# A change to a kernel

A Trainium2 kernel in raw Bass. Each change is traced through the code before it is run; then its result is given, and at the end why.

## The inputs

From the reference program:

~~~python
D_MODEL = 1024
BATCH = 1
SEQ = 1024
DEPTH = 1
DEC_BATCH = 8
DEC_SEQ = 8
PAST_LEN = 4096
PAGE_SIZE = 128
MLA_HEADS = 8
NOPE_DIM = 64
ROPE_DIM = 32
V_DIM = 64
Q_LORA = 384
KV_LORA = 256
MLA_WIDTH = MLA_HEADS * V_DIM
MLA_SCALE = (NOPE_DIM + ROPE_DIM) ** -0.5
ROPE_THETA = 10000.0
Q_BLOCK = 128
CONV_DIM = D_MODEL // 2
CONV_WIDTH = 3
MEM_LEN = 256
X_HEADS = 4
X_HEAD_DIM = 128
X_WIDTH = X_HEADS * X_HEAD_DIM
X_SCALE = X_HEAD_DIM ** -0.5
N_BRANCH = 3
NORM_EPS = 1e-6
DEEPNORM_ALPHA = (2 * DEPTH) ** 0.25
DEEPNORM_BETA = (8 * DEPTH) ** -0.25
NEG_INF = -1e30
SPLIT_SIZES = (Q_LORA, KV_LORA, ROPE_DIM, MLA_WIDTH,
               CONV_DIM, CONV_DIM, CONV_DIM, CONV_DIM,
               X_WIDTH, X_WIDTH, N_BRANCH * D_MODEL)
IN_COLS = int(sum(SPLIT_SIZES))
SPLIT_POINTS = tuple(int(v) for v in np.cumsum(SPLIT_SIZES)[:-1])
kernel_name = "hybrid_mla_shortconv_memxattn_step"
~~~

The reference program's inputs, by name, type and shape:

~~~text
x_prompt: float32 [1, 1024, 1024]
x_sample: float32 [8, 8, 1024]
mem_prompt: float32 [1, 256, 1024]
cache_ckv: float32 [1, 320, 128, 256]
cache_kr: float32 [1, 320, 128, 32]
cache_conv: float32 [1, 8, 2, 512]
cache_mem_k: float32 [1, 8, 256, 4, 128]
cache_mem_v: float32 [1, 8, 256, 4, 128]
page_table: int32 [8, 32]
w_in: float32 [1, 1024, 7328]
q_norm_g: float32 [1, 384]
kv_norm_g: float32 [1, 256]
w_uq: float32 [1, 384, 768]
w_uk: float32 [1, 256, 8, 64]
w_uv: float32 [1, 256, 8, 64]
conv_w: float32 [1, 3, 512]
w_mk: float32 [1, 1024, 512]
w_mv: float32 [1, 1024, 512]
w_p_mla: float32 [1, 512, 1024]
w_p_conv: float32 [1, 512, 1024]
w_p_x: float32 [1, 512, 1024]
w_o: float32 [1, 1024, 1024]
ln_g: float32 [1, 1024]
ln_b: float32 [1, 1024]
~~~

## The kernel

This version passes the check below. Parts that the changes do not touch are left out, as marked.

~~~python
from contextlib import ExitStack
import numpy as np
import concourse.bass as bass
from concourse import mybir
F32 = mybir.dt.float32
F32R = mybir.dt.float32r
I32 = mybir.dt.int32
ALU = mybir.AluOpType
ACT = mybir.ActivationFunctionType
AX = mybir.AxisListType.X
P = 128
BANK = 512
# ... lines 13 to 15 left out
SEQ, DECB, DECS, MEM = 1024, 8, 8, 256
CONV_W = 3
NS = DECB * DECS
T = SEQ + NS
NPT = SEQ // P
NT = NPT + 1
PAST, PAGE = 4096, 128
NPAGES = PAST // PAGE
H, NOPE, ROPE, VD = 8, 64, 32, 64
QK = NOPE + ROPE
HALF = ROPE // 2
QL, KVL = 384, 256
QT, CT = QL // P, KVL // P
MLAW, CONVD, XH, XD = H * VD, D // 2, 4, 128
XW = XH * XD
LAT = QL + KVL + ROPE
# ... lines 32 to 35 left out
NEG = -1e30
# ... lines 37 to 47 left out
def rows(i):
    return P if i < NPT else NS
# ... lines 50 to 53 left out
        self.nc, self.at = nc, at
# ... lines 55 to 61 left out
def project_latents(nc, ps, a, k, at):
# ... lines 63 to 72 left out
    k["uq"], k["ukv"] = m("p2_uq", [P, QT, H * QK]), m("p2_kv", [P, 2, CT, H * VD])
# ... lines 74 to 81 left out
    assert w_at + 4 * (2 * QT * H * QK + 4 * CT * H * VD) <= w_at + 8 * KT * LAT
    m = Map(nc, w_at)
    k["uqh"], k["uql"] = m("p2_uqh", [P, QT, H * QK], F32R), m("p2_uql", [P, QT, H * QK], F32R)
    k["kvh"], k["kvl"] = m("p2_kvh", [P, 2, CT, H * VD], F32R), m("p2_kvl", [P, 2, CT, H * VD], F32R)
# ... lines 86 to 91 left out
    krt, krs = m("p2_krt", [P, NT, ROPE]), m("p2_krs", [P, NT, ROPE])
    k["kr"] = m("p2_kr", [P, NT, ROPE])
# ... lines 94 to 96 left out
    with ExitStack() as c:
# ... lines 98 to 112 left out
        def _(sp):
# ... lines 114 to 122 left out
            def x_dma(i):
# ... lines 124 to 126 left out
                sp.dma_start(xs[0:rows(i), i % 2, :], src).then_inc(x_in[i % 2], 16)
# ... lines 128 to 156 left out
        def _(pe):
            pe.wait_ge(consts, 16)
            def turn(i):
                r = rows(i)
# ... lines 161 to 168 left out
            def latents(i):
                r, b = rows(i), 4 + 2 * (i % 2)
                tok = slice(i * P, i * P + r)
# ... lines 172 to 194 left out
            for h in range(XH):
                for n, (t0, tn) in enumerate(PIECES):
# ... lines 197 to 199 left out
                    wc = slice(h * P, (h + 1) * P)
# ... lines 201 to 206 left out
        def _(act):
            def x_hi(i):
                r = rows(i)
# ... lines 210 to 216 left out
            def squares(i):
                r = rows(i)
# ... lines 219 to 256 left out
        def _(dve):
            dve.memset(k["ssq"][NS:P, NT - 1, :], 1.0).then_inc(zeroed, 2)
# ... lines 259 to 262 left out
            def x_lo(i):
                r = rows(i)
                dve.wait_ge(xh_done, i + 1)
                src = ps[:, 2 * (i % 2):2 * (i % 2) + 2, :].rearrange("p b (j w) -> p (b j) w", w=P)
                tok = slice(i * P, i * P + r)
# ... lines 268 to 274 left out
            for i in range(NT):
                r, b = rows(i), 4 + 2 * (i % 2)
# ... lines 277 to 282 left out
            for j, n in ((0, QL), (1, KVL)):
                last = dve.tensor_scalar(ms[:, :, j:j + 1], k["ssq"][:, :, j:j + 1], 1.0 / n, EPS, ALU.mult, ALU.add)
# ... lines 285 to 289 left out
            for i in range(NT):
                r = rows(i)
# ... lines 292 to 306 left out
            for tt, r in ((slice(0, NPT), P), (slice(NPT, NT), NS)):
                dve.tensor_tensor(krt[0:r, tt], raw[0:r, tt], k["cos"][0:r, tt], ALU.mult)
                dve.tensor_tensor(krs[0:r, tt, 0:HALF], raw[0:r, tt, HALF:ROPE], k["sin"][0:r, tt, 0:HALF], ALU.mult)
                dve.tensor_tensor(krs[0:r, tt, HALF:ROPE], raw[0:r, tt, 0:HALF], k["sin"][0:r, tt, HALF:ROPE],
                                  ALU.mult).then_inc(kr_step, 1)
            dve.wait_ge(kr_step, 2)
            dve.tensor_tensor(kr[:, 0:NPT], krt[:, 0:NPT], krs[:, 0:NPT], ALU.add)
            dve.tensor_tensor(kr[0:NS, NPT], krt[0:NS, NPT], krs[0:NS, NPT], ALU.add)
# ... lines 315 to 317 left out
            dve.tensor_copy(k["cn"][:, :], tok[0:NS, NPT, QL:QL + KVL])
        @block.gpsimd
        def _(pool):
            for u in range(NW):
                hi, lo, t = halves(u)
                pool.wait_ge(wh_done, u + 1)
                mine = slice(0, CUT if u < KT else XW)
# ... lines 325 to 331 left out
def make_qkv(nc, ps, a, k, at):
    uqh, uql, kvh, kvl, kr, tok = k["uqh"], k["uql"], k["kvh"], k["kvl"], k["kr"], k["tok"]
    assert at <= k["qkv_at"] - 4 * (2 * QT * H * QK + 4 * CT * H * VD)
    m = Map(nc, k["qkv_at"])
    ch, cl = m("p2_ch", [P, 2, QT + CT, P], F32R), m("p2_cl", [P, 2, QT + CT, P], F32R)
    m = Map(nc, k["qkv_low"])
    t1, t2 = m("p2_t1", [P, H, ROPE]), m("p2_t2", [P, H, ROPE])
    m = Map(nc, k["qkv_at"] + 2 * 4 * 2 * (QT + CT) * P)
# ... lines 340 to 342 left out
    k["split_at"] = k["qkv_at"] + 2 * 4 * 2 * (QT + CT) * P
# ... lines 344 to 346 left out
    with ExitStack() as c:
# ... lines 348 to 355 left out
        def head_ends(n):
            part = HEAD_PARTS[n]
            hi, lo = (qh, ql) if part < 2 else (kh, kl)
            cols = slice((part % 2) * BANK, (part % 2 + 1) * BANK)
            return ps[0:QK, (2, 3, 0, 1)[n], :], hi[:, 0, cols], lo[:, 0, cols]
        @block.sync
        def _(sp):
            sp.dma_start(a["new_ckv_p"][0, 0].rearrange("(t p) c -> p t c", p=P),
                         tok[:, 0:NPT, QL:QL + KVL]).then_inc(out, 16)
            sp.dma_start(a["new_ckv_s"][0].rearrange("b s c -> (b s) c"),
                         tok[0:NS, NPT, QL:QL + KVL]).then_inc(out, 16)
            sp.dma_start(a["new_kr_p"][0, 0].rearrange("(t p) c -> p t c", p=P), kr[:, 0:NPT, :]).then_inc(out, 16)
            sp.dma_start(a["new_kr_s"][0].rearrange("b s c -> (b s) c"), kr[0:NS, NPT, :]).then_inc(out, 16)
            sp.wait_ge(out, 64)
        @block.tensor
        def _(pe):
            def turn(p):
                i = order[p]
                r, s = rows(i), p % 2
# ... lines 375 to 377 left out
                for t in range(QT + CT):
                    at_ = (2 * s, t * P) if t < QT else (2 * s + 1, (t - QT) * P)
                    last = pe.transpose(ps[:, at_[0], at_[1]:at_[1] + r], tok[0:r, i, t * P:(t + 1) * P],
                                        k["ident"][0:r, 0:r])
                if i == NPT:
                    last = pe.transpose(ps[0:ROPE, 2 * s + 1, CT * P:CT * P + r], kr[0:r, i, :], k["ident"][0:r, 0:r])
                last.then_inc(turned, 1)
            def queries(p):
                r, s = rows(order[p]), p % 2
# ... lines 387 to 390 left out
                for half in range(2):
                    cols = slice(half * 4 * QK, (half + 1) * 4 * QK)
# ... lines 393 to 397 left out
            def latent_part(p, j, done, kept):
                if p > 1:
                    pe.wait_ge(kept, p - 1)
                for t in range(CT):
                    for n, (x, w) in enumerate(((ch, kvh), (ch, kvl), (cl, kvh))):
                        last = pe.matmul(ps[:, 6 + j, :], x[:, p % 2, QT + t, :], w[:, j, t, :],
                                         start=(t == 0 and n == 0), stop=(t == CT - 1 and n == 2))
# ... lines 405 to 434 left out
        def _(act):
            def hi(p):
                i = order[p]
                r, s = rows(i), p % 2
# ... lines 439 to 444 left out
                c1 = ps[:, 2 * s + 1, 0:CT * P].rearrange("p (t w) -> p t w", w=P)
                nc.scalar.activation(ch[:, s, 0:QT, 0:r], c0[:, :, 0:r], ACT.Copy)
                last = nc.scalar.activation(ch[:, s, QT:QT + CT, 0:r], c1[:, :, 0:r], ACT.Copy)
                if i == NPT:
                    nc.scalar.activation(k["cnT"][:, :, :], c1[:, :, 0:r], ACT.Copy)
                    last = nc.scalar.activation(k["krT"][:, :], ps[0:ROPE, 2 * s + 1, CT * P:CT * P + r], ACT.Copy)
                last.then_inc(ch_done, 1)
            def keep_q(p):
                i = order[p]
                r = rows(i)
                act.wait_ge(q_done, p + 1)
                for half in range(2):
                    cols = slice(half * 4 * QK, (half + 1) * 4 * QK)
# ... lines 458 to 489 left out
        def _(dve):
            def lo(p):
                r, s = rows(order[p]), p % 2
# ... lines 493 to 498 left out
                c1 = ps[:, 2 * s + 1, 0:CT * P].rearrange("p (t w) -> p t w", w=P)
                dve.tensor_tensor(cl[:, s, 0:QT, 0:r], c0[:, :, 0:r], f32(ch[:, s, 0:QT, 0:r]), ALU.subtract)
                last = dve.tensor_tensor(cl[:, s, QT:QT + CT, 0:r], c1[:, :, 0:r], f32(ch[:, s, QT:QT + CT, 0:r]),
                                         ALU.subtract)
                last.then_inc(cl_done, 1)
            def rope(p):
                i = order[p]
                r = rows(i)
# ... lines 507 to 509 left out
                qr = (k["q"][:, i, :] if i < NPT else k["q_s"][:, :]).rearrange("p (h n) -> p h n", n=QK)[:, :, NOPE:QK]
                cos = k["cos"][0:r, i, :].unsqueeze(1).broadcast_to([r, H, ROPE])
                sin = k["sin"][0:r, i, :].unsqueeze(1).broadcast_to([r, H, ROPE])
                dve.tensor_tensor(t1[0:r], qr, cos, ALU.mult)
                dve.tensor_tensor(t2[0:r, :, 0:HALF], qr[:, :, HALF:ROPE], sin[:, :, 0:HALF], ALU.mult)
                dve.tensor_tensor(t2[0:r, :, HALF:ROPE], qr[:, :, 0:HALF], sin[:, :, HALF:ROPE], ALU.mult).then_inc(q_rope, 1)
                dve.wait_ge(q_rope, 2 * p + 1)
                dve.tensor_tensor(qr, t1[0:r], t2[0:r], ALU.add).then_inc(q_rope, 1)
            def key_rope(i):
                dve.tensor_copy(k["k"][:, i, :, NOPE:QK], kr[:, i, :].unsqueeze(1).broadcast_to([P, H, ROPE])
# ... lines 520 to 537 left out
def prompt_attention(nc, ps, a, k, at):
# ... lines 539 to 543 left out
    PR, PT, LAG = 8, 4, 3
# ... lines 545 to 576 left out
        both = [(2 * m, 0), (2 * m, 1), (2 * m + 1, 0), (2 * m + 1, 1)]
        return both if m < j else [both[0], both[1], both[3]]
    with ExitStack() as c:
# ... lines 580 to 582 left out
        scored, maxed, exped, recd, normed = sem("scored"), sem("maxed"), sem("exped"), sem("recd"), sem("normed")
# ... lines 584 to 591 left out
        def turn_ends(item):
            _, n, part = item
            hi, lo = (qh, ql) if part < 2 else (kh, kl)
            cols = slice((part % 2) * BANK, (part % 2 + 1) * BANK)
# ... lines 596 to 606 left out
        def _(pe):
# ... lines 608 to 627 left out
            def scores(n):
                h, i = units[n]
                s, b = h % 2, 2 * (n % 2)
                if h and n % NPT == 0:
                    pe.wait_ge(lo_done, 4 * h - 1)
                elif h and n % NPT == 2:
                    pe.wait_ge(lo_done, 4 * h)
                if n >= 2:
                    pe.wait_ge(exped, n - 1)
                q = slice(i * P, (i + 1) * P)
                for ck in range(i // 4 + 1):
                    k0, kn = ck * BANK, min(BANK, (i + 1) * P - ck * BANK)
                    diag = ck == i // 4
                    for j, (x, w) in enumerate(((qh, kh), (qh, kl), (ql, kh))):
                        last = pe.matmul(ps[:, b + ck, 0:kn], x[:, s, q], w[:, s, k0:k0 + kn],
                                         start=(j == 0), stop=(j == 2 and not diag))
                    if diag:
                        last = pe.matmul(ps[:, b + ck, kn - P:kn], id_r[:, :], caus_r[:, :], start=False, stop=True)
                last.then_inc(scored, 1)
# ... lines 647 to 660 left out
            for g in range(NB + LAG):
                if g < NB:
                    scores(2 * g)
                if not pairs(g - LAG):
                    scores(2 * g + 1)
                    for item in turns(g):
                        turn(item)
                for x, pair in enumerate(pairs(g - LAG)):
                    for item in pair:
                        turn_probs(item)
                    if x == 0 and g < NB:
                        scores(2 * g + 1)
# ... lines 673 to 681 left out
        def _(act):
            def high(item):
                act.wait_ge(turned, place[item] + 1)
                if item[1] >= 2:
                    act.wait_ge(scored, (item[1] - 1) * NPT)
# ... lines 687 to 725 left out
        def _(dve):
# ... lines 727 to 737 left out
            def row_max(n):
                w, b = (units[n][1] + 1) * P, 2 * (n % 2)
                dve.wait_ge(scored, n + 1)
# ... lines 741 to 749 left out
            def join(g):
# ... lines 751 to 756 left out
                dve.tensor_tensor(out[:, q0:QB], ps[0:VD, 6 + g % 2, q0:QB], low[:, g % 2, q0:QB],
                                  ALU.add).then_inc(y_done, 1)
# ... lines 759 to 783 left out
G = NPAGES // 4
NG = DECB * G
LAG, NAT, RAWR, PRE = G + 2, G + 11, 8, 16
def decode_space(nc, k, at):
    e = {}
    m = Map(nc, at)
    e["qlat"], e["qrope"] = m("p5_qlat", [P, CT, H, NS]), m("p5_qrope", [P, H, NS])
    e["mask"] = m("p5_mask", [H * DECS, DECB, NS])
    e["pages"], e["rows"] = m("p5_pages", [P, DECB * NPAGES], I32), m("p5_rows", [P, NG], I32)
    e["row_in"] = m("p5_row_in", [P, 1])
    e["raw_r"] = m("p5_rawr", [P, RAWR, 4 * ROPE])
    e["end"] = k["top"] + 4 * QT * H * QK - 16 * NAT * KVL
    assert m.at <= e["end"]
    m = Map(nc, e["end"])
    e["raw_c"] = m("p5_rawc", [P, NAT, 4, KVL])
    e["raw_in"] = [k["sem"](f"p5_raw_in{j}") for j in range(NAT)]
    e["raw_r_in"] = [k["sem"](f"p5_raw_r_in{j}") for j in range(RAWR)]
    return e
def load_pages(sp, a, e, regs, n):
    s = n % NAT
# ... lines 804 to 809 left out
def gather_rotary(nc, a, e, n):
    rows_in = a["cache_kr"].rearrange("o n (p a) c -> (o n p) (a c)", a=4)
    nc.gpsimd.indirect_dma_start(e["raw_r"][:, n % RAWR, :], None, rows_in,
                                 bass.IndirectOffsetOnAxis(e["rows"][:, n:n + 1], 0),
                                 bounds_check=32 * a["cache_ckv"].shape[1] - 1).then_inc(e["raw_r_in"][n % RAWR], 16)
def cross_prompt(nc, ps, a, k, at, e):
# ... lines 816 to 821 left out
    kT = m("p4_kT", [P, XH, MEM])
    PR = 4
    pr, pt = m("p4_pr", [P, PR, MEM]), m("p4_pt", [P, 2, MT, BANK])
    wukT, qsT = m("p5_wukT", [NOPE, H, KVL]), m("p5_qsT", [NOPE, H, NS])
# ... lines 826 to 829 left out
    with ExitStack() as c:
# ... lines 831 to 836 left out
        k_turned, kt_done = sem("k_turned"), sem("kt_done")
        scored, maxed, exped, recd = sem("scored"), sem("maxed"), sem("exped"), sem("recd")
# ... lines 839 to 842 left out
        def _(sp):
# ... lines 844 to 847 left out
            sp.dma_start(e["mask"][:, :, :], a["new_mask"]).then_inc(got, 16)
# ... lines 849 to 858 left out
        def _(pe):
# ... lines 860 to 864 left out
            for h in range(H):
                last = pe.transpose(ps[0:QK, 4, h * NS:(h + 1) * NS], k["q_s"][:, h * QK:(h + 1) * QK],
                                    k["ident"][0:NS, 0:NS])
            last.then_inc(q_turned, 1)
            for t in range(CT):
# ... lines 870 to 873 left out
            for kind in range(2):
                if kind:
                    pe.wait_ge(q_kept, 1)
                    pe.wait_ge(uk_kept, 1)
                    for t in range(CT):
                        for h in range(H):
                            last = pe.matmul(ps[:, 7 - 3 * t, h * NS:(h + 1) * NS], wukT[:, h, t * P:(t + 1) * P],
# ... lines 881 to 895 left out
            pe.wait_ge(kt_done, 1)
            pe.wait_ge(kv_kept, 4)
            def scores(n):
                i, h = units[n]
                if n >= 3:
                    pe.wait_ge(exped, n - 2)
                pe.matmul(ps[:, n % 3, 0:MEM], k["qx"][:, h, i * P:(i + 1) * P], kT[:, h, :],
                          start=True, stop=True).then_inc(scored, 1)
# ... lines 904 to 921 left out
            for n in range(NU + 5):
                if n < NU:
                    scores(n)
# ... lines 925 to 960 left out
        def _(dve):
            dve.wait_ge(q_turned, 1)
            q = ps[:, 4, :].rearrange("p (h w) -> p h w", w=NS)
            dve.tensor_copy(qsT[:, :, :], q[0:NOPE])
            for j in range(4):
                last = dve.tensor_copy(qrope[j * ROPE:(j + 1) * ROPE, :, :], q[NOPE:QK])
            last.then_inc(q_kept, 1)
            dve.wait_ge(uk_turned, 1)
            for z in range(2):
                for t in range(CT):
# ... lines 971 to 974 left out
            for j in range(4):
                part = slice(32 * j, 32 * (j + 1))
                last = dve.tensor_scalar(e["rows"][part, :], e["pages"][part, :].rearrange("p (n z) -> p n z", z=4)[:, :, j],
                                         32.0, e["row_in"][part, :], ALU.mult, ALU.add)
            last.then_inc(rows_done, 1)
            for kind in range(2):
                if kind:
                    dve.wait_ge(lat_done, 1)
                    for t in range(CT):
# ... lines 984 to 989 left out
            dve.tensor_copy(kT[:, :, :].rearrange("p h w -> p (h w)"),
                            ps[:, 4:6, :].rearrange("p b w -> p (b w)")).then_inc(kt_done, 1)
            for n in range(NU + 1):
                if n < NU:
                    dve.wait_ge(scored, n + 1)
# ... lines 995 to 1018 left out
def late_space(nc, k, e):
# ... lines 1020 to 1026 left out
    def x_free(part, t):
        lo = x_at + 4 * T * (part * KT + t) - e["end"]
        slots = range(lo // (16 * KVL), min((lo + 4 * T - 1) // (16 * KVL), NAT - 1) + 1)
        return max(max(n for n in range(NG) if n % NAT == s) for s in slots) + 1
    late["x_free"] = x_free
    return late
def decode_attention(nc, ps, a, k, at, e, late):
    m = Map(nc, at)
    STEPS = range(0, NG + LAG + 2, 2)
    side_of = {n: j + 1 for j, n in enumerate(n for n in STEPS if n + 2 < NG or (n - LAG) % G == 0)}
    R = H * DECS
    HK = BANK // 2
    raw_c, raw_r, raw_in, raw_r_in = e["raw_c"], e["raw_r"], e["raw_in"], e["raw_r_in"]
    qlat, qrope, mask, wuv = e["qlat"], e["qrope"], e["mask"], k["ukv"][:, 1]
    kT, rT = m("p5_kT", [P, 8, BANK]), m("p5_rT", [P, 4, P])
    sc, zero = m("p5_sc", [P, NAT, HK]), m("p5_zero", [P, HK])
    sn = m("p5_sn", [R, 2, NS])
    pt = m("p5_pt", [P, 2, 2, P])
    ptn = m("p5_ptn", [NS, 2, R])
    qc, qr = m("p5_qc", [P, 2, CT, R]), m("p5_qr", [P, 2, 4, R])
    gmax, nmax, mh = m("p5_gmax", [P, 2, G + 2]), m("p5_nmax", [P, 2]), m("p5_mh", [P, 2])
    tots, tot, rec = m("p5_tots", [P, 2, G + 1]), m("p5_tot", [P, 2]), m("p5_rec", [R, 2])
    tlow, tsum = m("p5_tlow", [R, 2]), m("p5_tsum", [R, 2])
    olow, osum = m("p5_olow", [R, KVL]), m("p5_osum", [R, KVL])
    oT = m("p5_oT", [P, CT, H, NS])
    assert m.at <= k["kv_at"]
    with ExitStack() as c:
        sem = lambda n: k["sem"]("p5_" + n)
        turned, kt_done = sem("turned"), sem("kt_done")
        r_turned, rt_done = sem("r_turned"), sem("rt_done")
        q_ready, cleared = sem("q_ready"), sem("cleared")
        scored, s_done = sem("scored"), sem("s_done")
        upper, shifted, low_max, maxed, exped = (sem("upper"), sem("shifted"), sem("low_max"), sem("maxed"),
                                                 sem("exped"))
        tot_done, tot_shift, tot_sum, recd = sem("tot_done"), sem("tot_shift"), sem("tot_sum"), sem("recd")
        p_turned, pt_done = sem("p_turned"), sem("pt_done")
        pv_done, olow_done, osum_done = sem("pv_done"), sem("olow_done"), sem("osum_done")
        o_normed, y_done = sem("o_normed"), sem("y_done")
        block = c.enter_context(nc.Block())
        item = lambda b, g: b * (G + 1) + g
        @block.sync
        def _(sp):
            regs = [sp.alloc_register(f"page{j}") for j in range(4)]
            for n in range(PRE, NG):
                if n >= NAT:
                    sp.wait_ge(pv_done, n - NAT + 1)
                load_pages(sp, a, e, regs, n)
                b = n - (NG - 2 * G)
                if 0 <= b < KV_EARLY:
                    load_mem(sp, a, late["kv"][:, b], b, k["kv_early"][b])
            for part, t in X_EARLY:
                sp.wait_ge(pv_done, late["x_free"](part, t))
                load_x(sp, k, late, part, t)
        @block.tensor
        def _(pe):
            def turn(n):
                s = n % NAT
                pe.wait_ge(raw_in[s], 64 * (n // NAT + 1))
                for t in range(CT):
                    u = CT * n + t
                    if u >= 3:
                        pe.wait_ge(kt_done, u - 2)
                    for j in range(4):
                        last = pe.transpose(ps[:, u % 3, j * P:(j + 1) * P], raw_c[:, s, j, t * P:(t + 1) * P],
                                            k["ident"][:, :])
                    last.then_inc(turned, 1)
            def turn_side(n):
                p = n - LAG
                if n in side_of:
                    pe.wait_ge(rt_done, side_of[n])
                for x in (n + 2, n + 3):
                    if x < NG:
                        pe.wait_ge(raw_r_in[x % RAWR], 16 * (x // RAWR + 1))
                        last = pe.transpose(ps[:, 3, x % 2 * P:(x % 2 + 1) * P], raw_r[:, x % RAWR, :], k["ident"][:, :])
                if 0 <= p < NG and p % G == 0:
                    pe.wait_ge(exped, p // G * (G + 1) + 1)
                    last = pe.transpose(ps[0:NS, 3, 2 * P:2 * P + R], sn[:, p // G % 2, :], k["ident"][0:R, 0:R])
                if p >= G and p % G == 0:
                    pe.wait_ge(o_normed, p // G)
                    for t in range(CT):
                        w = slice((5 + t) * R, (6 + t) * R)
# ... lines 1108 to 1138 stand in the diff
                    pe.wait_ge(pt_done, p // 2)
                for w in range(4):
                    last = pe.transpose(ps[:, 6, w * P:(w + 1) * P], sc[:, (p + w // 2) % NAT, w % 2 * P:(w % 2 + 1) * P],
                                        k["ident"][:, :])
                last.then_inc(p_turned, 1)
            def values(n):
                b, g = n // G, n % G
                pe.wait_ge(pt_done, n // 2 + 1)
                if g == 0:
                    if b:
                        pe.wait_ge(osum_done, b)
                    pe.matmul(ps[0:R, 7, 0:KVL], ptn[:, b % 2, :], k["cn"][:, :], start=True, stop=False)
                for f in range(2):
                    for e in range(2):
                        last = pe.matmul(ps[e * R:(e + 1) * R, 7, 0:KVL], pt[:, n % 2, f, e * R:(e + 1) * R],
                                         raw_c[:, n % NAT, 2 * e + f, :], start=(g == 0 and f == 0 and e == 1),
                                         stop=(g == G - 1 and f == 1))
                last.then_inc(pv_done, 1)
            turn(0)
            turn(1)
            turn_side(-2)
            for n in STEPS:
                p = n - LAG
                for x in (n + 2, n + 3):
                    if x < NG:
                        turn(x)
                if n in side_of:
# ... lines 1166 to 1174 stand in the diff
            pe.wait_ge(rt_done, len(side_of) + 1)
            for h in range(H):
                for t in range(CT):
                    last = pe.matmul(ps[0:VD, 0, h * NS:(h + 1) * NS], wuv[:, t, h * VD:(h + 1) * VD], oT[:, t, h, :],
                                     start=(t == 0), stop=(t == CT - 1))
            last.then_inc(y_done, 1)
        @block.scalar
        def _(act):
            def copies(n):
                for t in range(CT):
# ... lines 1185 to 1191 stand in the diff
                if g == -1 and b >= 2:
                    act.wait_ge(tot_done, b - 1)
                r = R if g < 0 else P
                x = sn[:, b % 2, :] if g < 0 else sc[:, (b * G + g) % NAT, :]
                nc.scalar.activation(x, x, ACT.Exp, bias=nmax[0:r, b % 2:b % 2 + 1],
                                     accum_out=tots[0:r, b % 2, g + 1:g + 2]).then_inc(exped, 1)
            copies(0)
            copies(1)
            for n in STEPS:
                b, g = n // G, n % G
                for x in (n + 2, n + 3):
                    if x < NG:
                        copies(x)
                if G <= n < NG + G:
                    if g == 0:
                        exps(b - 1, -1)
                    exps(b - 1, g)
                    exps(b - 1, g + 1)
                p = n - LAG + 1
                if 0 <= p < NG and p % G == G - 1:
                    s = p // G
                    act.wait_ge(pv_done, (s + 1) * G)
                    if s:
                        act.wait_ge(osum_done, s)
                    nc.scalar.activation(olow[:, :], ps[R:2 * R, 7, 0:KVL], ACT.Copy).then_inc(olow_done, 1)
        @block.vector
        def _(dve):
# ... lines 1219 to 1225 stand in the diff
                for j in range(4):
                    part = slice(j * ROPE, (j + 1) * ROPE)
                    last = dve.tensor_copy(qr[part, s, j, :].rearrange("p (h w) -> p h w", w=DECS), qrope[part, :, tok])
                last.then_inc(q_ready, 1)
            def side(n):
                p = n - LAG
# ... lines 1232 to 1238 stand in the diff
                    last = dve.tensor_copy(ptn[:, p // G % 2, :], ps[0:NS, 3, 2 * P:2 * P + R])
                if p >= G and p % G == 0:
                    b = p // G - 1
                    src = ps[:, 3, 5 * R:(5 + CT) * R].rearrange("p (t h w) -> p t h w", h=H, w=DECS)
                    for t in range(CT):
                        last = dve.tensor_copy(oT[:, t, :, b * DECS:(b + 1) * DECS], src[:, t])
                last.then_inc(rt_done, 1)
# ... lines 1246 to 1258 stand in the diff
                    dve.wait_ge(s_done, it)
# ... lines 1260 to 1269 stand in the diff
                        dve.wait_ge(low_max, b - 1)
                    dve.tensor_copy(gmax[0:R, s, G + 1:G + 2], mh[R:P, s:s + 1]).then_inc(shifted, 1)
                    dve.wait_ge(shifted, b + 1)
                    dve.wait_ge(s_done, it + 1)
                    if b >= 2:
                        dve.wait_ge(exped, (b - 1) * (G + 1))
                    dve.tensor_reduce(nmax[0:R, s:s + 1], gmax[0:R, s, :], AX, ALU.max, negate=True).then_inc(low_max, 1)
                    dve.wait_ge(low_max, b + 1)
                    dve.tensor_copy(nmax[R:P, s:s + 1], nmax[0:R, s:s + 1]).then_inc(maxed, 1)
            def probs(p):
                dve.wait_ge(p_turned, p // 2 + 1)
                if p:
                    dve.wait_ge(pv_done, p)
                dve.tensor_copy(pt[:, :, :, :].rearrange("p g f w -> p (g f w)"), ps[:, 6, :]).then_inc(pt_done, 1)
            def total(b):
                s = b % 2
                dve.wait_ge(exped, (b + 1) * (G + 1))
                if b >= 2:
                    dve.wait_ge(tot_shift, b - 1)
                    dve.wait_ge(o_normed, b - 1)
                dve.tensor_reduce(tot[:, s:s + 1], tots[:, s, :], AX, ALU.add).then_inc(tot_done, 1)
                dve.wait_ge(tot_done, b + 1)
                dve.tensor_copy(tlow[:, s:s + 1], tot[R:P, s:s + 1]).then_inc(tot_shift, 1)
                dve.wait_ge(tot_shift, b + 1)
                dve.tensor_tensor(tsum[:, s:s + 1], tot[0:R, s:s + 1], tlow[:, s:s + 1], ALU.add).then_inc(tot_sum, 1)
                dve.wait_ge(tot_sum, b + 1)
                dve.reciprocal(rec[:, s:s + 1], tsum[:, s:s + 1]).then_inc(recd, 1)
            def finish(b):
                dve.wait_ge(olow_done, b + 1)
                if b:
                    dve.wait_ge(rt_done, side_of[b * G + LAG] + 1)
                dve.tensor_tensor(osum[:, :], ps[0:R, 7, 0:KVL], olow[:, :], ALU.add).then_inc(osum_done, 1)
                dve.wait_ge(osum_done, b + 1)
                dve.wait_ge(recd, b + 1)
                dve.tensor_scalar(osum[:, :], osum[:, :], rec[:, b % 2:b % 2 + 1], None, ALU.mult).then_inc(o_normed, 1)
            dve.memset(zero[:, :], 0.0)
            dve.memset(qr[:, :, :, :], 0.0)
            dve.memset(tots[:, :, :], 0.0).then_inc(cleared, 1)
            dve.wait_ge(cleared, 1)
            queries(0)
            side(-2)
            for n in STEPS:
                b, g = n // G, n % G
                p = n - LAG
                if n in side_of:
                    side(n)
                if 0 <= p < NG:
                    probs(p)
                    if p % G == 4:
                        total(p // G)
                for x in (n, n + 1):
                    if x < NG:
                        keep_scores(x)
                if g == 4 and b + 1 < DECB:
                    queries(b + 1)
                if 0 <= p < NG and p % G == G - 2:
                    finish(p // G)
            dve.wait_ge(y_done, 1)
            src = ps[0:VD, 0, :].rearrange("p (j z w) -> p j z w", z=2, w=NS)
            for z in range(2):
                dve.tensor_copy(k["y_mla"][z * VD:(z + 1) * VD, :, SEQ:T], src[:, :, z, :])
        @block.gpsimd
        def _(pool):
            for n in range(RAWR, NG):
                pool.wait_ge(r_turned, (n - RAWR) // 2 + 1)
                gather_rotary(nc, a, e, n)
def merge_jobs():
    jobs = []
    for br, z0 in ((1, C_ZC), (2, C_ZX), (0, C_ZM)):
        for j in range(4):
            if br == 1:
                jobs += [("c", br, j, C_C + j * P), ("h", br, j, C_H + j * P), ("b", br, j, C_B + j * P)]
            jobs.append(("z", br, j, z0 + j * P))
        gates = [("gate", br, d, C_G + br * D + d * P) for d in range(KT)]
        projs = [("proj", br, d, d * P) for d in range(KT)]
        jobs += gates + projs if br == 0 else [job for pair in zip(gates, projs) for job in pair]
    return jobs
UK, RAW, HL, ST, EARLY = 4, 4, 6, 8, 4
def merge_units(jobs):
    return [(j, u) for j, job in enumerate(jobs) for u in range(1 if job[0] == "proj" else 2)]
# ... lines 1350 to 1376 left out
def cross_decode(nc, ps, a, k, at, e):
# ... lines 1378 to 1383 left out
    R = P // XH
    kv_late = m("p6_kv", [P, DECB - KV_EARLY, 2, MT, XW])
    kT = m("p6_kT", [P, 2, XH, MEM])
    q = m("p6_q", [P, DECB, XH, R])
# ... lines 1388 to 1396 left out
    with ExitStack() as c:
# ... lines 1398 to 1400 left out
        k_turned, kt_low, kt_high, scored, maxed, exped, recd = (
            sem("k_turned"), sem("kt_low"), sem("kt_high"), sem("scored"), sem("maxed"), sem("exped"), sem("recd"))
# ... lines 1403 to 1427 left out
        def _(pe):
# ... lines 1429 to 1438 left out
            def scores(b):
                pe.wait_ge(kt_low, b + 1)
                pe.wait_ge(kt_high, b + 1)
                if b == 0:
                    pe.wait_ge(q_done, XH)
                if b:
                    pe.wait_ge(exped, b)
                for h in range(XH):
                    last = pe.matmul(ps[h * R:(h + 1) * R, 4, 0:MEM], q[:, b, h, :], kT[:, b % 2, h, :], start=True,
                                     stop=True, tile_position=(0, h * R))
                last.then_inc(scored, 1)
# ... lines 1450 to 1456 left out
            def values(b):
# ... lines 1458 to 1460 left out
                for j in range(MT):
                    for h in range(XH):
                        last = pe.matmul(ps[h * R:(h + 1) * R, 6, 0:XD], pt[:, b % 2, j, h * R:(h + 1) * R],
                                         kv(b)[:, 1, j, h * XD:(h + 1) * XD], start=(j == 0), stop=(j == MT - 1),
                                         tile_position=(0, h * R))
# ... lines 1466 to 1478 left out
            for r in range(DECB + 4):
                in_step(((r, turn), (r - 1, scores), (r - 2, turn_probs), (r - 3, values), (r - 4, turn_out)))
# ... lines 1481 to 1483 left out
        def _(act):
            def keys(b):
                act.wait_ge(k_turned, b + 1)
                if b >= 2:
                    act.wait_ge(scored, b - 1)
                nc.scalar.activation(kT[:, b % 2, 2:4, :].rearrange("p h w -> p (h w)"), ps[:, 2 * (b % 2) + 1, :],
# ... lines 1490 to 1509 left out
        def _(dve):
# ... lines 1511 to 1515 left out
            def keys(b):
                dve.wait_ge(k_turned, b + 1)
                if b >= 2:
                    dve.wait_ge(scored, b - 1)
                dve.tensor_copy(kT[:, b % 2, 0:2, :].rearrange("p h w -> p (h w)"), ps[:, 2 * (b % 2), :]
                                ).then_inc(kt_low, 1)
            def maxima(b):
                dve.wait_ge(scored, b + 1)
# ... lines 1524 to 1539 left out
            def keep_y(b):
                dve.wait_ge(o_turned, b + 1)
                src = ps[:, 7, 0:P].rearrange("p (h w) -> p h w", w=R)
# ... lines 1543 to 1554 left out
def merge(nc, ps, a, k, e):
# ... lines 1556 to 1586 left out
    with ExitStack() as c:
# ... lines 1588 to 1602 left out
        def wo_part(w):
            return slice(w // 2 * P, (w // 2 + 1) * P), slice(w % 2 * BANK, (w % 2 + 1) * BANK)
        @block.sync
        def _(sp):
# ... lines 1607 to 1616 left out
            def r_dma(i):
                if i >= 2:
                    sp.wait_ge(h_done, i - 1)
                sp.dma_start(xr[0:rows(i), i % 2, :], x_src(i, "x_prompt", "x_sample")).then_inc(r_in[i % 2], 16)
# ... lines 1621 to 1625 left out
            for i in range(NT):
                if i + 2 < NT:
                    r_dma(i + 2)
                for cut in range(1 if i < NT - 1 else 2):
                    cols = slice(0, D) if i < NT - 1 else slice(cut * BANK, (cut + 1) * BANK)
                    sp.wait_ge(ready, i + cut + 1)
                    sp.dma_start(x_src(i, "y_p", "y_s")[:, cols], hb[0:rows(i), i % 2, cols]).then_inc(out[i % 2], 16)
# ... lines 1633 to 1636 left out
        def _(pe):
# ... lines 1638 to 1655 left out
            for i in range(NT):
                r = rows(i)
# ... lines 1658 to 1688 left out
        def _(act):
# ... lines 1690 to 1719 left out
            for i in range(NT):
                r = rows(i)
# ... lines 1722 to 1738 left out
        def _(dve):
# ... lines 1740 to 1758 left out
            for g, (n, i) in enumerate(pieces):
# ... lines 1760 to 1762 left out
                if g >= TAIL:
# ... lines 1764 to 1774 left out
                    dve.tensor_tensor(z, z, mt[:, j, t0:t0 + tn], ALU.add).then_inc(zed, 1)
# ... lines 1776 to 1787 left out
                if kind == "h":
# ... lines 1789 to 1804 left out
                    for w in range(CONV_W):
# ... lines 1806 to 1808 left out
                        for x, y in ((pp[:, w:w + SEQ], co[:, 0:SEQ]), (pd[:, :, w:w + DECS], cd)):
                            if w:
                                last = dve.scalar_tensor_tensor(out=y, in0=x, scalar=tap, in1=y, op0=ALU.mult, op1=ALU.add)
# ... lines 1812 to 1844 left out
                elif kind == "proj":
# ... lines 1846 to 1852 left out
                    else:
# ... lines 1854 to 1857 left out
                        dve.tensor_tensor(dst, dst, x, ALU.add).then_inc(summed, 1)
# ... lines 1859 to 1865 left out
            for i in range(NT):
                r, s = rows(i), i % 2
# ... lines 1868 to 1872 left out
                if i < NT - 1:
                    dve.wait_ge(o_done, i + 1)
                    src = ps[0:r, 2 * s:2 * s + 2, :].rearrange("p b w -> p (b w)")
                    dve.scalar_tensor_tensor(out=h, in0=xr[0:r, s, :], scalar=ALPHA, in1=src, op0=ALU.mult,
                                             op1=ALU.add).then_inc(h_done, 1)
# ... lines 1878 to 1880 left out
                else:
                    for half in range(2):
                        cols = slice(half * BANK, (half + 1) * BANK)
                        dve.wait_ge(o_done, i + 1 + half)
                        dve.scalar_tensor_tensor(out=h[:, cols], in0=xr[0:r, s, cols], scalar=ALPHA,
                                                 in1=ps[0:r, 2 * s + half, :], op0=ALU.mult, op1=ALU.add).then_inc(h_done, 1)
# ... lines 1887 to 1892 left out
                dve.tensor_scalar(one(ve), mv[0:r, s, 1:2], EPS, None, ALU.add).then_inc(eps_in, 1)
# ... lines 1894 to 1897 left out
                for cut in range(n_cut):
                    cols = slice(cut * D // n_cut, (cut + 1) * D // n_cut)
# ... lines 1900 to 1904 left out
                    dve.scalar_tensor_tensor(out=h[:, cols], in0=h[:, cols], scalar=one(rs), in1=b_b[0:r, cols],
                                             op0=ALU.mult, op1=ALU.add).then_inc(ready, 1)
def hybrid_step(nc, a):
    with ExitStack() as c:
        ps = c.enter_context(nc.psum_tensor("ps", [P, 8, BANK], F32))
# ... lines 1910 to 1924 left out
        k |= {"ssq": keep("ssq", [P, NT, 2]), "q_s": keep("q_s", [NS, H * QK]), "qx_s": keep("qx_s", [P, XH, NS])}
# ... lines 1926 to 1932 left out
        k["top"] = TOP - 4 * (QT * H * QK + 2 * CT * H * VD)
        attn = Map(nc, keep.at)
        k["cos"], k["sin"] = attn("cos", [P, NT, ROPE]), attn("sin", [P, NT, ROPE])
        k["cnT"], k["krT"], k["cn"] = attn("cnT", [P, CT, NS]), attn("krT", [ROPE, NS]), attn("cn", [NS, KVL])
# ... lines 1937 to 1959 left out
def tables():
    pos = np.zeros((NT, P), np.float32)
    pos[:NPT] = np.arange(SEQ, dtype=np.float32).reshape(NPT, P)
    pos[NPT, :NS] = np.tile(PAST + np.arange(DECS, dtype=np.float32), DECB)
    freq = np.float32(10000.0) ** (-np.arange(HALF, dtype=np.float32) * np.float32(2.0 / ROPE))
# ... lines 1965 to 1970 left out
    new = np.full((H, DECS, DECB, DECB, DECS), NEG)
    for b in range(DECB):
        for s in range(DECS):
            new[:, s, b, b, :s + 1] = 0.0
    new = new.reshape(H * DECS, DECB, NS)
    row_in = (np.arange(P) % 32)[:, None]
    return {"ident": np.eye(P), "cos": cos, "sin": sin, "causal": causal, "new_mask": new,
# ... lines 1978 to 1981 left out
_OUTS = [("y_p", (1, SEQ, D)), ("y_s", (DECB, DECS, D)), ("new_ckv_p", (1, 1, SEQ, KVL)),
         ("new_kr_p", (1, 1, SEQ, ROPE)), ("new_conv_p", (1, 1, 2, CONVD)), ("new_mem_k", (1, 1, MEM, XH, XD)),
         ("new_mem_v", (1, 1, MEM, XH, XD)), ("new_ckv_s", (1, DECB, DECS, KVL)),
         ("new_kr_s", (1, DECB, DECS, ROPE)), ("new_conv_s", (1, DECB, 2, CONVD))]
# ... lines 1986 to 1999 left out
~~~

## The check

Each version is built for the chip and then run in the instruction-level simulator with its race detector on. The run must end, and the outputs must be finite and agree with the reference within bounds. A version can fail by a data race, a semaphore race, a deadlock, NaN or inf, wrong values, a read of memory that it has not written, or a refusal by the build. The simulator fills memory that was never written with NaN and refuses most reads of bytes that still belong to an earlier tile.

## Change 1, to the kernel above

~~~diff
--- before.py
+++ after.py
@@ -1108,31 +1108,30 @@
                         last = pe.transpose(ps[:, 3, w], osum[:, t * P:(t + 1) * P], k["ident"][0:R, 0:R])
                 last.then_inc(r_turned, 1)
             def scores(n):
-                b, g = n // G, n % G
-                it, q = item(b, g), b % 2
-                bank = 4 + it % 2
+                b, q, new = n // G, n // G % 2, n % G == G - 2
                 pe.wait_ge(q_ready, b + 1)
-                if it >= 2:
-                    pe.wait_ge(s_done, it - 1)
+                pe.wait_ge(s_done, item(b, n % G))
+                pe.wait_ge(kt_done, CT * (n + 2))
                 for t in range(CT):
-                    u = CT * n + t
-                    pe.wait_ge(kt_done, u + 1)
-                    for e in range(2):
-                        pe.matmul(ps[e * R:(e + 1) * R, bank, 0:HK], qc[:, q, t, :], kT[:, u % 8, e * HK:(e + 1) * HK],
-                                  start=(t == 0), stop=False)
+                    u = (CT * n + t) % 8
+                    for f in range(2):
+                        for e in range(2):
+                            at_ = (2 * e + f) * P
+                            pe.matmul(ps[e * R:(e + 1) * R, 4 + f, 0:2 * P].rearrange("p (x w) -> p x w", w=P),
+                                      qc[:, q, t, :], kT[:, u:u + CT + 1:CT, at_:at_ + P], start=(t == 0), stop=False)
                 pe.wait_ge(rt_done, n // 2 + 1)
-                for f in range(2):
-                    for e in range(2):
-                        last = pe.matmul(ps[e * R:(e + 1) * R, bank, f * P:(f + 1) * P], qr[:, q, 2 * e + f, :],
-                                         rT[:, n % 4, :], start=False, stop=(f == 1))
+                for x in (n, n + 1):
+                    for j in range(4):
+                        rows, (e, f) = slice(j * ROPE, (j + 1) * ROPE), divmod(j, 2)
+                        last = pe.matmul(ps[e * R:(e + 1) * R, 4 + f, x % 2 * P:(x % 2 + 1) * P], qr[rows, q, j, :],
+                                         rT[rows, x % 4, :], start=False, stop=(x > n and not (new and j == 0)),
+                                         tile_position=(j * ROPE, e * R))
+                if new:
+                    o = ps[0:R, 4, 2 * P:2 * P + NS]
+                    for t in range(CT):
+                        pe.matmul(o, qc[:, q, t, :], k["cnT"][:, t, :], start=False, stop=False)
+                    last = pe.matmul(o, qr[0:ROPE, q, 0, :], k["krT"][:, :], start=False, stop=True)
                 last.then_inc(scored, 1)
-                if g == G - 1:
-                    it += 1
-                    pe.wait_ge(s_done, it - 1)
-                    o = ps[0:R, 4 + it % 2, 0:NS]
-                    for t in range(CT):
-                        pe.matmul(o, qc[:, q, t, :], k["cnT"][:, t, :], start=(t == 0), stop=False)
-                    pe.matmul(o, qr[0:ROPE, q, 0, :], k["krT"][:, :], start=False, stop=True).then_inc(scored, 1)
             def turn_probs(p):
                 pe.wait_ge(exped, p // G * (G + 1) + 3 + p % G)
                 if p:
@@ -1166,9 +1165,8 @@
                     turn_side(n)
                 if 0 <= p < NG:
                     turn_probs(p)
-                for x in (n, n + 1):
-                    if x < NG:
-                        scores(x)
+                if n < NG:
+                    scores(n)
                 for x in (p, p + 1):
                     if 0 <= x < NG:
                         values(x)
@@ -1185,7 +1183,7 @@
                     u = CT * n + t
                     act.wait_ge(turned, u + 1)
                     if n >= 4:
-                        act.wait_ge(scored, item((n - 4) // G, (n - 4) % G) + 1)
+                        act.wait_ge(scored, (n - 4) // 2 + 1)
                     nc.scalar.activation(kT[:, u % 8, :], ps[:, u % 3, :], ACT.Copy).then_inc(kt_done, 1)
             def exps(b, g):
                 act.wait_ge(maxed, b + 1)
@@ -1219,7 +1217,7 @@
             def queries(b):
                 s = b % 2
                 if b >= 2:
-                    dve.wait_ge(scored, item(b - 2, G) + 1)
+                    dve.wait_ge(scored, (b - 1) * G // 2)
                 tok = slice(b * DECS, (b + 1) * DECS)
                 for t in range(CT):
                     dve.tensor_copy(qc[:, s, t, :].rearrange("p (h w) -> p h w", w=DECS), qlat[:, t, :, tok])
@@ -1232,7 +1230,7 @@
                 dve.wait_ge(r_turned, side_of.get(n, 0) + 1)
                 if n + 2 < NG:
                     if n >= 2:
-                        dve.wait_ge(scored, item((n - 1) // G, (n - 1) % G) + 1)
+                        dve.wait_ge(scored, n // 2)
                     x = (n + 2) % 4
                     last = dve.tensor_copy(rT[:, x:x + 2, :].rearrange("p g w -> p (g w)"), ps[:, 3, 0:2 * P])
                 if 0 <= p < NG and p % G == 0:
@@ -1246,13 +1244,14 @@
             def keep_scores(n):
                 b, g = n // G, n % G
                 it = item(b, g)
-                dve.wait_ge(scored, it + 1)
+                dve.wait_ge(scored, n // 2 + 1)
                 if n >= NAT:
                     dve.wait_ge(p_turned, (n - NAT) // 2 + 1)
                 if g == 0 and b >= 2:
                     dve.wait_ge(maxed, b - 1)
-                dve.tensor_tensor_reduce(sc[:, n % NAT, :], ps[:, 4 + it % 2, 0:HK], zero[:, :], 1.0, -3e38,
-                                         ALU.add, ALU.max, gmax[:, b % 2, g:g + 1]).then_inc(s_done, 1)
+                two = lambda x: x.rearrange("p (f w) -> p f w", w=P)
+                dve.tensor_tensor_reduce(two(sc[:, n % NAT, :]), ps[:, 4:6, n % 2 * P:(n % 2 + 1) * P], two(zero[:, :]),
+                                         1.0, -3e38, ALU.add, ALU.max, gmax[:, b % 2, g:g + 1]).then_inc(s_done, 1)
                 if g == G - 1:
                     it += 1
                     s = b % 2
@@ -1260,10 +1259,9 @@
                     if b >= 2:
                         dve.wait_ge(shifted, b - 1)
                     dve.tensor_reduce(mh[R:P, s:s + 1], gmax[R:P, s, 0:G], AX, ALU.max).then_inc(upper, 1)
-                    dve.wait_ge(scored, it + 1)
                     if b >= 2:
                         dve.wait_ge(p_turned, (b - 2) * G // 2 + 1)
-                    dve.tensor_tensor_reduce(sn[:, s, :], ps[0:R, 4 + it % 2, 0:NS], mask[:, b, :], 1.0, -3e38,
+                    dve.tensor_tensor_reduce(sn[:, s, :], ps[0:R, 4, 2 * P:2 * P + NS], mask[:, b, :], 1.0, -3e38,
                                              ALU.add, ALU.max, gmax[0:R, s, G:G + 1]).then_inc(s_done, 1)
                     dve.wait_ge(upper, b + 1)
                     if b >= 2:
~~~

### Trace

1. Hunks. Constants: G = 8, NG = 64, R = 64, HK = 256, CT = 2, ROPE = 32, NS = 64, LAG = 10, STEPS = 0, 2, ..., 74.
- Hunk 1: `scores(n)` handles groups n and n+1 together. It writes PSUM banks 4 and 5 by `f`, reads `kT` with a strided slice, splits the rotary matmuls into four row tiles with `tile_position`, moves the new-token scores to `ps[0:R, 4, 2*P:2*P+NS]` with `start=False`, and increments `scored` once.
- Hunk 2: one `scores(n)` call per step.
- Hunks 3 to 5: the `scored` waits in `copies`, `queries` and `side` are rescaled.
- Hunk 6: `keep_scores` waits `scored >= n//2+1` and reads `ps[:, 4:6, ...]`.
- Hunk 7: one `scored` wait is dropped; `sn` reads columns 256:320 of bank 4.

2. Counts of `scored`. `scores(n)` for even n brings it to n/2+1, 32 at n = 62.
- `copies(n)` overwrites `kT` slots of group n-4 (u % 8). n = 4, 5 wait for 1, given by `scores(0)`, which reads groups 0 and 1. n = 63 waits for 30, given by `scores(58)`, which reads group 59.
- `queries(2)` waits for 4, given by `scores(6)`, the last reader of `qc[:, 0]` for batch 0. `queries(7)` waits for 24, given by `scores(46)`, the end of batch 5.
- `side(2)` writes `rT` slots 0:2 and waits for 1; `side(60)` writes slots 2:4 and waits for 30, and `scores(58)` read slots 2, 3.
- `keep_scores(0)`, `(1)` wait for 1; `(63)` waits for 32.
One engine increments in program order, and every value names the right call.

3. Can the waits in `scores` deadlock? `s_done >= item(b, n%G)`: n = 0 needs 0, n = 2 needs 2 (`keep_scores(0)`, `(1)`), n = 8 needs 9 (eight groups plus `sn`), n = 62 needs 69. Each comes from the `keep_scores` calls of DVE step n-2, which need only `scores(n-2)` and earlier work. `kt_done >= 2(n+2)`: n = 0 needs 4, from `copies(0)`, `copies(1)`; n = 62 needs 128, the total. `turn(n+3)` has u = 2n+7 and needs `kt_done >= 2n+5`, the first copy of `copies(n+2)`, which waits for `scored >= n/2`, given in step n-2. `rt_done >= n//2+1` is the value both old calls used. No cycle forms, and the `s_done` wait orders every DVE read of banks 4 and 5 before the next overwrite.

4. Latent matmuls. n = 0, t = 0: `kT[:, 0:3:2, ...]` takes slots 0, 2, groups 0 and 1 at t = 0. t = 1 takes slots 1, 3. n = 2: u = 4, 5, slices 4:7:2 and 5:8:2, within 8 slots. Output `[64, 2, 128]` at partitions e*64, bank 4+f, 256 columns; column block x holds group n+x, keys (2e+f)*128 onward. The four `start=True` matmuls cover four distinct pairs of bank and partition half, so none clears another's partial sum. `keep_scores` collects block n%2 of both banks into `sc` as (f, w), the layout `turn_probs` and `values` (`2*e+f`) expect. Both DVE inputs are `[128, 2, 128]`, one from PSUM.

5. New-token scores with `start=False`: do they add onto stale data? The Trainium skill, page PSUM — Partial Sum Buffer, states that a first matmul clears the written-bits of the whole bank on the quadrants it writes, and that a later matmul overwrites where the bit is clear. At n = 6 the matmul t = 0, f = 0, e = 0 clears bank 4 on partitions 0:64. Columns 256:320 get no write until the `cnT` matmul at t = 0, which overwrites; t = 1 and the `krT` matmul add. `stop` is withheld for j = 0 when `new`, so the group stays open. The `sn` read in `keep_scores(7)` follows `scored >= 4`, which rides on the `krT` matmul, so the dropped wait is covered. Values hold here.

6. Rotary matmuls, operands. `qr[rows, q, j, :]` is `[32, 64]` and `rT[rows, x%4, :]` is `[32, 128]`, both starting at partition 32j. `queries` writes `qr[part, s, j, :]` on the same rows, and `side` writes all 128 partitions of `rT`. Row position j*32 matches the operands' start, column position e*64 matches the output's start. The product equals the old zero-padded K = 128 product.

7. Rotary matmuls, banks and partitions, for n = 0:
- x = 0: j = 0 writes bank 4, partitions 0:64, row tile 0; j = 1 bank 5, 0:64, row tile 32; j = 2 bank 4, 64:128, row tile 64; j = 3 bank 5, 64:128, row tile 96; columns 0:128.
- x = 1: the same four, columns 128:256.
Each bank and quadrant is written by one row tile only: bank 4 low by tile 0 twice, bank 4 high by tile 64 twice. Each bank, however, is written by two different row tiles: bank 4 by 0 and 64, bank 5 by 32 and 96. No wait stands among these eight matmuls; the only increment is `last.then_inc(scored, 1)`.

8. Does that pairing conflict? The Trainium skill, page TensorE: Matmul & The Clock Gate, states that matmuls on distinct row groups run concurrently, starting a few nanoseconds apart, so program order does not keep j = 0 and j = 2 apart in time. The Trainium skill, page PSUM — Partial Sum Buffer, quotes the vendor rule that different column tiles may share a bank on disjoint partitions, but different row tiles may not access the same bank at once, and that software must synchronise them. Against this, the measured collision on that page is for one bank and quadrant, and here the two row tiles also sit in different column tiles and quadrants. The vendor rule is worded by bank with no exception for quadrants. Under it j = 0 and j = 2 break the rule in bank 4 at n = 0, as do j = 1 and j = 3 in bank 5. The old rotary matmuls used all 128 rows and had no such pair; the `tile_position=(0, h * R)` uses in `cross_decode` are column tiles only.

9. Neighbours. The last latent matmul (full rows, bank 5 high) precedes j = 0 with only the `rt_done` wait between; it overlaps every row group. At n = 6 the full-row `cnT` matmul follows j = 3 likewise. The `krT` matmul is row tile 0 into bank 4 low, as in the old form. `turn_side` uses bank 3, `turn_probs` bank 6, `values` bank 7, all untouched. No SBUF is added.

10. Weighing. Semaphore counts, overwrites of `kT`, `rT`, `qc`, `qr`, the layout and the written-bits all close on printed lines. The open item is steps 7 and 8: two row tiles writing one bank with no semaphore between them, first at `scores(0)`, in every step. If the rule is applied per quadrant the version is clean and passes; if per bank, it fails as a PSUM bank conflict, reported in the run or possibly at build. The forecast is the bank conflict.

Verdict before the run: it fails with a data race (chance of passing: 42 in 100).

### Result

The version passed the check. It also gave the right result on a Trainium2 chip.

## Why change 1 passed

A near version failed with a data race:

~~~text
PsumBankConflict: PSUM bank conflict (core 0): PE WRITE(ps) and the earlier PE WRITE(ps) both use PSUM bank 4, partitions 0-31, and nothing orders them: the earlier instruction is PE instruction #2269 and engine PE is only synchronized with PE instructions through #2246. PSUM collision: two Tensor Engine matmuls from different row tiles (stationary operands at SBUF partitions 0 and 32, tiling mode 32x64) write the same PSUM bank quadrant (partitions 0-63 and 0-63) without ordering. The PE array runs different row tiles of one tiling mode concurrently; on trn2 this is NRT error 1004 (PSUM_COLLISION) at 4 or more fp32 columns per matmul and silently wrong sums at 1-2 columns.
[cut]
~~~

From that version to this one (the hunks that bear on the fault; 5 others are left out):

~~~diff
--- before.py
+++ after.py
@@ -1108,39 +1108,29 @@
                         last = pe.transpose(ps[:, 3, w], osum[:, t * P:(t + 1) * P], k["ident"][0:R, 0:R])
                 last.then_inc(r_turned, 1)
-            def latent_scores(n):
-                b, g = n // G, n % G
-                it, q = item(b, g), b % 2
+            def scores(n):
+                b, q, new = n // G, n // G % 2, n % G == G - 2
                 pe.wait_ge(q_ready, b + 1)
-                if it >= 2:
-                    pe.wait_ge(s_done, it - 1)
+                pe.wait_ge(s_done, item(b, n % G))
+                pe.wait_ge(kt_done, CT * (n + 2))
                 for t in range(CT):
-                    u = CT * n + t
-                    pe.wait_ge(kt_done, u + 1)
-                    for e in range(2):
-                        pe.matmul(ps[e * R:(e + 1) * R, 4 + it % 2, 0:HK], qc[:, q, t, :],
-                                  kT[:, u % 8, e * HK:(e + 1) * HK], start=(t == 0), stop=False)
-            def rotary_scores(n, j):
-                b, g = n // G, n % G
-                rows, (e, f) = slice(j * ROPE, (j + 1) * ROPE), divmod(j, 2)
-                return pe.matmul(ps[e * R:(e + 1) * R, 4 + item(b, g) % 2, f * P:(f + 1) * P], qr[rows, b % 2, j, :],
-                                 rT[rows, n % 4, :], start=False, stop=(f == 1), tile_position=(j * ROPE, e * R))
-            def scores(n):
-                b = n // G
-                latent_scores(n)
-                latent_scores(n + 1)
+                    u = (CT * n + t) % 8
+                    for f in range(2):
+                        for e in range(2):
+                            at_ = (2 * e + f) * P
+                            pe.matmul(ps[e * R:(e + 1) * R, 4 + f, 0:2 * P].rearrange("p (x w) -> p x w", w=P),
+                                      qc[:, q, t, :], kT[:, u:u + CT + 1:CT, at_:at_ + P], start=(t == 0), stop=False)
                 pe.wait_ge(rt_done, n // 2 + 1)
-                for x, j in ((n, 0), (n, 2), (n + 1, 1), (n + 1, 3)):
-                    rotary_scores(x, j)
-                rotary_scores(n, 1)
-                rotary_scores(n, 3).then_inc(scored, 1)
-                rotary_scores(n + 1, 0)
-                rotary_scores(n + 1, 2).then_inc(scored, 1)
-                if (n + 1) % G == G - 1:
-                    it, q = item(b, G), b % 2
-                    pe.wait_ge(s_done, it - 1)
-                    o = ps[0:R, 4 + it % 2, 0:NS]
+                for x in (n, n + 1):
+                    for j in range(4):
+                        rows, (e, f) = slice(j * ROPE, (j + 1) * ROPE), divmod(j, 2)
+                        last = pe.matmul(ps[e * R:(e + 1) * R, 4 + f, x % 2 * P:(x % 2 + 1) * P], qr[rows, q, j, :],
+                                         rT[rows, x % 4, :], start=False, stop=(x > n and not (new and j == 0)),
+                                         tile_position=(j * ROPE, e * R))
+                if new:
+                    o = ps[0:R, 4, 2 * P:2 * P + NS]
                     for t in range(CT):
-                        pe.matmul(o, qc[:, q, t, :], k["cnT"][:, t, :], start=(t == 0), stop=False)
-                    pe.matmul(o, qr[0:ROPE, q, 0, :], k["krT"][:, :], start=False, stop=True).then_inc(scored, 1)
+                        pe.matmul(o, qc[:, q, t, :], k["cnT"][:, t, :], start=False, stop=False)
+                    last = pe.matmul(o, qr[0:ROPE, q, 0, :], k["krT"][:, :], start=False, stop=True)
+                last.then_inc(scored, 1)
             def turn_probs(p):
                 pe.wait_ge(exped, p // G * (G + 1) + 3 + p % G)
~~~

The riskiest place is the eight row-tiled rotary matmuls in `scores`, with no wait among them. The output `ps[e * R:(e + 1) * R, 4 + f, ...]` with `(e, f) = divmod(j, 2)` keeps them apart:

- bank 4, partitions 0:64: row tile 0
- bank 5, 0:64: row tile 32
- bank 4, 64:128: row tile 64
- bank 5, 64:128: row tile 96

The deciding rule, stated in the message, is that unordered matmuls from different row tiles of one tiling mode must not write the same bank quadrant. The Trainium skill, page PSUM — Partial Sum Buffer, measures that collision per bank and quadrant, but also quotes a vendor sentence worded per bank, which is stricter than the message.

The near version has the same `tile_position` but picks the bank by group, `4 + item(b, g) % 2`, and uses `f` only for columns. So `j = 0` and `j = 1` of one group both write partitions 0:64 of one bank, from row tiles 0 and 32. That fits "SBUF partitions 0 and 32" and "partitions 0-63 and 0-63"; the likely pair is `(n, 0)` and `rotary_scores(n, 1)`.

This version keeps two row tiles per bank, on different quadrants. The chip run gave the right result; repeated chip runs: not run.

The trace in hindsight. Step 7 held the closing fact: "Each bank and quadrant is written by one row tile only". Step 8 overrode it with "The vendor rule is worded by bank with no exception for quadrants", and step 10 forecast on that reading. It assumed that the check applies the coarser wording, although step 8 itself noted that the measured collision is for one bank and quadrant. The same PSUM page gives its guarding rule as bank by quadrant and calls guarding by bank the simple version. In the code, `j = 0` and `j = 2` share bank 4 but write partitions 0:64 and 64:128, so they share no quadrant.

Step 9's "into bank 4 low, as in the old form" is inexact: the old form alternated banks by `4 + it % 2`. The `krT` matmul is safe because it and `j = 0` both use row tile 0. The semaphore counts in steps 2 and 3 recount correctly.

To carry over. When a change adds row-tiled matmuls with no wait between them, tabulate bank, output partitions and row tile for each one. A conflict to forecast is two row tiles of one tiling mode in one bank and quadrant; sharing a bank on different quadrants passed here.
